# A change to a kernel

A Trainium2 kernel in Tile. Each change is traced through the code before it is run; then its result is given, and at the end why.

## The inputs

From the reference program:

~~~python
D_MODEL = 1024
BATCH = 1
SEQ = 512
DEPTH = 1
HEAD_DIM = 64
N_HEADS_A = 8
N_KV_A = 2
GROUP_A = N_HEADS_A // N_KV_A
N_HEADS_B = 8
WINDOW = 128
WIN_BLOCK = 128
T5_BUCKETS = 32
T5_MAX_DIST = 128
GRID_W = 64
NA_ROWS = 8
NA_COLS = 16
PEER_HEADS = 8
PEER_KEYS = 128
N_EXPERTS = PEER_KEYS * PEER_KEYS
PEER_QDIM = 256
PEER_HALF = PEER_QDIM // 2
PEER_TOPK = 16
PEER_CHUNK = 128
EPS = 1e-6
NEG = -1e30
W_QA = N_HEADS_A * HEAD_DIM
W_KVA = N_KV_A * HEAD_DIM
W_B = N_HEADS_B * HEAD_DIM
D_MIX = W_QA + W_B
D_IN = W_QA + 2 * W_KVA + 3 * W_B
IN_SPLITS = [W_QA, W_QA + W_KVA, W_QA + 2 * W_KVA, W_QA + 2 * W_KVA + W_B, W_QA + 2 * W_KVA + 2 * W_B]
A_Q_HEADS = 8
A_KV_HEADS = 2
A_GROUP = A_Q_HEADS // A_KV_HEADS
B_HEADS = 4
B_V_DIM = 2 * HEAD_DIM
A_Q = A_Q_HEADS * HEAD_DIM
A_KV = A_KV_HEADS * HEAD_DIM
B_QK = B_HEADS * 2 * HEAD_DIM
B_V = B_HEADS * B_V_DIM
MIX_WIDTH = A_Q + B_V
IN_WIDTH = A_Q + 2 * A_KV + 2 * B_QK + B_V
D_FF = 4 * D_MODEL
ROPE_THETA = 10000.0
def setup_inputs(seed=0):
    out = dict(first_inputs(seed))
    for name, value in second_inputs(seed + 1).items():
        if name != "x":
            out[name + "_2"] = value
    return out
def setup_inputs(seed=0):
    import zlib
    import numpy as np
    out = dict(_drawn_inputs(seed))
    spreads = {}
    factors = {'norm1_g': 4.501,
     'sink_a': 8.0,
     'out_norm_a': 4.168,
     'out_norm_b': 4.125,
     'a_q_norm_g_2': 8.0,
     'a_k_norm_g_2': 8.0,
     'b_q_norm_g_2': 5.29,
     'b_k_norm_g_2': 7.051,
     'lambda_q1_2': 5.926,
     'lambda_k1_2': 4.593,
     'lambda_q2_2': 4.564,
     'lambda_k2_2': 8.0}
    for name, (base, spread) in spreads.items():
        noise = np.random.default_rng([zlib.crc32(name.encode()), seed]).standard_normal(out[name].shape)
        drawn = base * np.exp(spread * noise) if base else spread * noise
        out[name] = __import__('jax').numpy.asarray(drawn.astype(out[name].dtype))
    for name, factor in factors.items():
        out[name] = (out[name] * factor).astype(out[name].dtype)
    return out
~~~

## The kernel

This version passes the check below. Parts that the changes do not touch are left out, as marked.

~~~python
from contextlib import ExitStack
import numpy as np
import concourse.bass as bass
import concourse.tile as tile
from concourse import mybir
F32 = mybir.dt.float32
F32R = mybir.dt.float32r
F16 = mybir.dt.float16
U32 = mybir.dt.uint32
I32 = mybir.dt.int32
AF = mybir.ActivationFunctionType
ALU = mybir.AluOpType
AX = mybir.AxisListType
PSUM = bass.MemoryType.PSUM
P = 128
T = 512
D = 1024
KD = 8
EPS = 1e-6
NEG = -1e30
ROWS, COLS = 8, 64
NCH = 128
GRP = 8
NPRE = 44
def _groups():
    pre, fresh = [list(range(*r, 2)) for r in ((0, NPRE), (NPRE, NCH))]
    ngrp, out = NCH // GRP, []
    for g in range(ngrp):
        n = 1 if g == 0 else (len(pre) + ngrp - g - 1) // (ngrp - g)
        pairs = [pre.pop(0) for _ in range(n)]
        pairs += [fresh.pop(0) for _ in range(GRP // 2 - n)]
        out.append([c + j for c in pairs for j in range(2)])
    assert not pre and not fresh
    return out
GROUPS = _groups()
RSQRT_SEED = float(0x5F3759DF)
BOFF = [0, 2, 5, 8, 10]
GSC = 2.0 ** 15
BAND = [(0, 2), (0, 3), (1, 4), (2, 4)]
VEC_COLS = {
    "b_ada": (0, 48), "norm1_g": (48, 8), "norm2_g": (56, 8), "final_g": (64, 8),
    "attn_norm_g_2": (72, 8), "mlp_norm_g_2": (80, 8), "out_norm_a": (88, 4),
    "out_norm_b": (92, 4), "sink_a": (96, 8), "b_subln_g_2": (104, 1),
}
NVEC = 105
def build(tc, a, out, stop=None, tap=None):
    nc = tc.nc
    PE, V, S, G = nc.tensor, nc.vector, nc.scalar, nc.gpsimd
    ld = nc.sync.dma_start
    st = nc.scalar.dma_start
    cnt = [0]
    def nm(s):
        cnt[0] += 1
        return f"{s}_{cnt[0]}"
    def taps(name, ap):
        if tap and name in tap:
            st(tap[name], ap)
    def f(ap):
        return ap.bitcast(F32)
    def bc(ap, axis, shape):
        return ap.unsqueeze(axis).broadcast_to(shape)
    with (
        tc.tile_pool(name="const", bufs=1) as cp,
        tc.tile_pool(name="act", bufs=1) as actp,
        tc.tile_pool(name="w", bufs=1) as wp,
        tc.tile_pool(name="ps", bufs=2, space=PSUM) as pp,
        tc.tile_pool(name="dr", bufs=1, space=bass.MemoryType.DRAM) as dp,
    ):
        phase = [None]
        PSB = {"mm": 2, "S": 3, "T": 2, "O": 1}
        def psum(tag="mm"):
            return pp.tile([P, T], F32, name=nm("p" + tag), tag=tag, bufs=PSB[tag])
        TB = {"sq": 2, "nt": 2, "ot": 2, "g": 2, "acc": 2}
        pools = {}
        def scoped(key, **kw):
            es = ExitStack()
            pools[key] = es.enter_context(tc.tile_pool(name=nm(key), **kw))
            return es
        def big(name="g"):
            tag = name if name in TB else "g"
            return pools["tmp"].tile([P, T], F32, name=nm(name), tag=tag, bufs=TB[tag])
        def small(name, n=4):
            return cp.tile([P, n], F32, name=nm(name), tag=f"sm{n}", bufs=4 if n == 16 else 12)
        def tmp(name, shape=(P, T), dt=F32, bufs=2):
            return phase[0].tile(list(shape), dt, name=nm(name), tag=name, bufs=bufs)
        ident = cp.tile([P, P], F32, name="ident")
        ones = cp.tile([P, P], F32, name="ones")
        vec = cp.tile([P, NVEC], F32, name="vec")
        rowv = cp.tile([P, 8, 64], F32, name="rowv")
        ada = cp.tile([P, 48], F32, name="ada")
        xt = cp.tile([P, KD, T], F32, name="xt")
        ah = actp.tile([P, KD, T], F32R, name="ah")
        al = actp.tile([P, KD, T], F32R, name="al")
        def vcol(name):
            o, n = VEC_COLS[name]
            return vec[:, o:o + n]
        def rawtile():
            return wp.tile([P, 1024], F32, name=nm("wr"), tag="wr", bufs=3)
        def wtile():
            return wp.tile([P, 1024], F32R, name=nm("w"), tag="w", bufs=6)
        def load_split(src, dst=None):
            raw = rawtile()
            hi, lo = dst or (wtile(), wtile())
            ld(raw, src)
            S.copy(hi, raw)
            G.tensor_tensor(lo, raw, f(hi), op=ALU.subtract)
            return hi, lo
        def mm3(ps, wh, wl, xh, xl, first, last):
            PE.matmul(ps, wh, xh, start=first, stop=False)
            PE.matmul(ps, wh, xl, start=False, stop=False)
            PE.matmul(ps, wl, xh, start=False, stop=last)
        firsts = []
        def start(srcs, ws=None):
            ws = ws or [load_split(s) for s in srcs]
            ps, done = [], []
            def go(order=range(KD)):
                if not ps:
                    ps.extend(psum(t) for t in ("mm", "mm", "S", "O")[:len(ws)])
                for k in order:
                    c = slice(k * P, (k + 1) * P)
                    for (hi, lo), p in zip(ws, ps):
                        mm3(p, hi[:, c], lo[:, c], ah[:, k], al[:, k], not done, len(done) == KD - 1)
                    done.append(k)
                if len(done) == KD:
                    firsts.extend(ps)
            return go
        def linear_t(src, tag="mm", queued=True):
            if firsts and queued:
                return firsts.pop(0)
            hi, lo = load_split(src)
            ps = psum(tag)
            for k in range(KD):
                c = slice(k * P, (k + 1) * P)
                mm3(ps, hi[:, c], lo[:, c], ah[:, k], al[:, k], k == 0, k == KD - 1)
            return ps
        def to_rows(ps):
            sb = big("cp")
            S.copy(sb, ps)
            pr = psum("mm")
            for t in range(4):
                PE.transpose(pr[:, t * P:(t + 1) * P], sb[:, t * P:(t + 1) * P], ident)
            return pr
        def rsqrt(y, v, scale, src=None):
            V.tensor_scalar(v, v if src is None else src, scale, EPS, op0=ALU.mult, op1=ALU.add)
            V.tensor_scalar(y.bitcast(I32), v.bitcast(I32), 1, None, op0=ALU.logical_shift_right)
            V.tensor_scalar(y.bitcast(I32), y.bitcast(I32), -1.0, RSQRT_SEED, op0=ALU.mult, op1=ALU.add)
            t = small("nr", max(8, v.shape[1]))[:, :v.shape[1]]
            for _ in range(3):
                V.scalar_tensor_tensor(t, y, -0.5, y, op0=ALU.mult, op1=ALU.mult)
                V.tensor_tensor(t, t, v, op=ALU.mult)
                V.scalar_tensor_tensor(y, t, 1.5, y, op0=ALU.add, op1=ALU.mult)
        class Sums:
            def __init__(self, n, acc=None, tile=None, scale=None):
                self.n, self.i, self.acc = n, 0, acc or (lambda: big("acc"))
                self.tile = tile or (lambda: big("sq"))
                self.scale = scale
            def add(self, x):
                kw = {} if self.scale is None else {"scale": self.scale[:, self.i:self.i + 1]}
                if self.i == 0:
                    self.acc = self.acc()
                sq = self.acc if self.i == 0 else self.tile()
                S.activation(sq, x, AF.Square, **kw)
                self.i += 1
                if self.i == self.n:
                    self.last = sq
                elif self.i > 1:
                    G.tensor_tensor(self.acc, sq, self.acc, op=ALU.add)
            def columns(self):
                parts = [self.acc] if self.n == 1 else [self.acc, self.last]
                ps = psum("T")
                for t in range(4):
                    for j, p in enumerate(parts):
                        PE.matmul(ps[:, t * P:(t + 1) * P], p[:, t * P:(t + 1) * P], ones,
                                  start=j == 0, stop=j == len(parts) - 1)
                return ps.rearrange("p (t n) -> p t n", t=4)[:, :, 0]
        def spread(y):
            dg = big("dg")
            ps = psum("T")
            for t in range(4):
                c = slice(t * P, (t + 1) * P)
                V.tensor_scalar(dg[:, c], ident, y[:, t:t + 1], None, op0=ALU.mult)
                PE.matmul(ps[:, c], ones, dg[:, c], start=True, stop=True)
            return ps
        def rstd_of(sums, dim):
            v, y = small("v"), small("y")
            rsqrt(y, v, 1.0 / dim, sums.columns())
            return spread(y)
        def rstd(tiles, dim):
            sums = Sums(len(tiles))
            for x in tiles:
                sums.add(x)
            return rstd_of(sums, dim)
        def split_to(k, src, bias=None, pool=False):
            if bias is None:
                S.copy(ah[:, k], src)
                (G if pool else V).tensor_tensor(al[:, k], src, f(ah[:, k]), op=ALU.subtract)
            elif pool:
                S.activation(src, src, AF.Identity, bias=bias)
                S.copy(ah[:, k], src)
                G.tensor_tensor(al[:, k], src, f(ah[:, k]), op=ALU.subtract)
            else:
                S.activation(ah[:, k], src, AF.Identity, bias=bias)
                V.scalar_tensor_tensor(al[:, k], src, bias, f(ah[:, k]), op0=ALU.add, op1=ALU.subtract)
        def norm_k(k, gcol, rr, shift=None):
            t = big("nt")
            V.scalar_tensor_tensor(t, xt[:, k], gcol[:, k:k + 1], rr, op0=ALU.mult, op1=ALU.mult)
            split_to(k, t, None if shift is None else shift[:, k:k + 1], k % 2 == 1)
        def norm_to_act(gcol, rr, shift=None):
            for k in range(KD):
                norm_k(k, gcol, rr, shift)
        def unperm(ap):
            return ap.rearrange("p (c r) -> p r c", r=ROWS)
        def plain(ap):
            return ap
        def evac_q(pool, ps_rows, view, scale):
            qs = pool.tile([P, T], F32R, name=nm("qs"), tag="qs", bufs=4)
            src = view(ps_rows)
            o = lambda ap: ap.rearrange("p (r c) -> p r c", r=ROWS) if view is unperm else ap
            S.activation(o(qs[0:64]), src, AF.Copy, scale=scale)
            V.scalar_tensor_tensor(o(qs[64:128]), src, scale, o(f(qs[0:64])), op0=ALU.mult, op1=ALU.subtract)
            return qs
        def evac_k(pool, ps_rows, view, tag="ks", bufs=8):
            k1 = pool.tile([P, T], F32R, name=nm("k1"), tag=tag, bufs=bufs)
            k2 = pool.tile([P, T], F32R, name=nm("k2"), tag=tag, bufs=bufs)
            src = view(ps_rows)
            o = lambda ap: ap.rearrange("p (r c) -> p r c", r=ROWS) if view is unperm else ap
            S.copy(o(k1[0:64]), src)
            V.tensor_tensor(o(k1[64:128]), src, o(f(k1[0:64])), op=ALU.subtract)
            S.copy(k2[64:128], f(k1[0:64]))
            V.tensor_copy(k2[0:64], f(k1[64:128]))
            return k1, k2
        def split_v(vst, ps):
            src = ps.rearrange("p (t h d) -> p t h d", t=4, d=64)
            S.copy(vst[:, :, :, 0], src)
            V.tensor_tensor(vst[:, :, :, 1], src, f(vst[:, :, :, 0]), op=ALU.subtract)
        def diag(col):
            d = phase[0].tile([P, P], F32, name=nm("diag"), tag="diag", bufs=4)
            G.tensor_tensor(d, ident, col.broadcast_to([P, P]), op=ALU.mult)
            return d
        def pv_out(po, dst, perm):
            t = big("ot")[0:64]
            S.copy(t, po[64:128])
            i0, i1 = po[0:64], t
            if perm:
                i0 = i0.rearrange("p (r c) -> p r c", r=ROWS)
                i1 = i1.rearrange("p (r c) -> p r c", r=ROWS)
                dst = unperm(dst)
            V.tensor_tensor(dst, i0, i1, op=ALU.add)
        def residual(src, xsrc, gate=None, acc=None, r=None, each=None):
            for n in range(KD):
                x = big("xr")
                ld(x, xsrc[:, n])
                ps = linear_t(src[n])
                if gate is None:
                    V.scalar_tensor_tensor(x, x, vcol("final_g")[:, n:n + 1], r, op0=ALU.mult, op1=ALU.mult)
                    V.tensor_tensor(xt[:, n], ps, x, op=ALU.add)
                else:
                    ins = V.scalar_tensor_tensor(xt[:, n], ps, gate[:, n:n + 1], x, op0=ALU.mult, op1=ALU.add)
                if acc is not None:
                    acc.add(xt[:, n])
                if each is not None:
                    with tc.issue_after(ins.ins):
                        each(n)
        V.memset(ones, 1.0)
        st(ident, a["ident"])
        st(vec, a["vecs"])
        st(rowv, a["rowv"])
        shift1, scale1, gate1 = ada[:, 0:8], ada[:, 8:16], ada[:, 16:24]
        shift2, scale2, gate2 = ada[:, 24:32], ada[:, 32:40], ada[:, 40:48]
        def ada_unit(jt, raw, silu, pool=False):
            ld(raw, a["w_ada"][jt])
            if pool:
                G.tensor_tensor(raw, raw, silu, op=ALU.mult)
                S.activation(raw, raw, AF.Copy, accum_out=ada[:, jt:jt + 1])
            else:
                V.tensor_tensor_reduce(raw, raw, silu, scale=1.0, scalar=0.0, op0=ALU.mult, op1=ALU.add,
                                       accum_out=ada[:, jt:jt + 1])
        def ada_bias(cols):
            V.tensor_tensor(ada[:, cols], ada[:, cols], vcol("b_ada")[:, cols], op=ALU.add)
        tmp_scope = scoped("tmp", bufs=2)
        with tc.tile_pool(name="b1", bufs=1) as bp:
            phase[0] = bp
            ca = bp.tile([P, D], F32, name="ca")
            ld(ca, a["c"])
            S.activation(ca, ca, AF.Silu)
            cd = dp.tile([P, D], F32, name="cd")
            st(cd, ca)
            pt = [[bp.tile([P, 2, 3, 256], F32R, name=f"pt{i}{j}") for j in "hl"] for i in range(2)]
            vsb = bp.tile([P, 4, 8, 2, 64], F32R, name="vsb")
            def spare(n):
                return bp.tile([P, 10 * P], F32, name=nm("ar"), tag=("s", "bb")[n % 2], bufs=2)[:, :D]
            acc = Sums(KD)
            for k in range(KD):
                if k % 2 == 0:
                    ld(xt[:, k:k + 2], a["x"][:, k:k + 2])
                acc.add(xt[:, k])
            rr = rstd_of(acc, D)
            w1 = a["w_in"]
            wv = vsb.rearrange("p t h s d -> p (t h s d)")
            gm = cp.tile([P, 8], F32, name="gm1")
            ws = []
            for k in range(KD):
                for j in range(2):
                    ada_unit(k + 8 * j, spare(j), ca, j == 0 and k % 2 == 1)
                if k < 4:
                    ws.append(load_split(w1[(4, 5, 0, 1)[k]], (wv[:, :1024], wv[:, 1024:2048]) if k == 3 else None))
                ada_bias(slice(k, k + 9, 8))
                V.scalar_tensor_tensor(gm[:, k:k + 1], scale1[:, k:k + 1], 1.0, vcol("norm1_g")[:, k:k + 1],
                                       op0=ALU.add, op1=ALU.mult)
                norm_k(k, gm, rr, shift1)
            start(None, ws)()
            taps("h1h", f(ah))
            taps("h1l", f(al))
            for pr in pt:
                for p_ in pr:
                    G.memset(f(p_[:, 0, 2, 0:P]), 0.0)
                    G.memset(f(p_[:, 1, 0, P:2 * P]), 0.0)
            o = xt
            place = [(0, 0), (1, 0), (2, 0), (0, 256)]
            def soft(qs, kk, bias, sink):
                mx, den, rd = small("mx"), small("den"), small("rd")
                pss = [psum("S") for _ in range(3)]
                st_ = bp.tile([P, 10 * P], F32, name=nm("s"), tag="s", bufs=2)
                sl = []
                for qt in range(4):
                    k0, k1 = BAND[qt]
                    b_, o_ = place[qt]
                    n = (k1 - k0) * P
                    ps = pss[b_][:, o_:o_ + n]
                    for j in range(2):
                        PE.matmul(ps, qs[:, qt * P:(qt + 1) * P], kk[j][:, k0 * P:k1 * P], start=j == 0, stop=j == 1)
                    s = st_[:, BOFF[qt] * P:BOFF[qt + 1] * P]
                    V.tensor_tensor_reduce(s, ps, bias(qt), scale=1.0, scalar=-3e38,
                                           op0=ALU.add, op1=ALU.max, accum_out=mx[:, qt:qt + 1])
                    sl.append(s)
                if sink is None:
                    V.tensor_scalar(mx, mx, -1.0, None, op0=ALU.mult)
                else:
                    V.tensor_scalar(mx, mx, sink, -1.0, op0=ALU.max, op1=ALU.mult)
                for qt in range(4):
                    S.activation(sl[qt], sl[qt], AF.Exp, bias=mx[:, qt:qt + 1], accum_out=den[:, qt:qt + 1])
                if sink is not None:
                    es = small("es")
                    S.activation(es, mx, AF.Exp, bias=sink)
# ... lines 345 to 378 left out
            vsa = bp.tile([P, 4, 2, 2, 64], F32R, name="vsa")
            split_v(vsa, vtp)
            def proj_a(i):
                qps = linear_t(w1[i])
                qss = [evac_q(bp, qps[64 * j:64 * j + 64], unperm, 0.125) for j in range(2)]
                return [(0, i, j, qss[j], ks[(2 * i + j) // 4]) for j in range(2)]
            def proj_b(i):
                vtp = to_rows(linear_t(w1[14 + i]))
                split_v(vsb[:, :, 2 * i:2 * i + 2], vtp)
                qps = linear_t(w1[6 + i])
                qss = [evac_q(bp, qps[64 * j:64 * j + 64], plain, 0.125) for j in range(2)]
                kps = linear_t(w1[10 + i])
                kss = [evac_k(bp, kps[64 * j:64 * j + 64], plain) for j in range(2)]
                return [(1, i, j, qss[j], kss[j]) for j in range(2)]
            def front(hd):
                kind, i, j, qs, kk = hd
                h = 2 * i + j
                if kind == 0:
                    bt = bp.tile([P, 3 * P], F32, name=nm("ba"), tag="ba", bufs=2)
                    ld(bt, a["bias_a"][h])
                    return soft(qs, kk, lambda qt: bt[:, (BAND[qt][0] - qt + 1) * P:(BAND[qt][1] - qt + 1) * P],
                                vcol("sink_a")[:, h:h + 1])
                bt = bp.tile([P, 10 * P], F32, name=nm("bb"), tag="bb", bufs=2)
                ld(bt, a["bias_b"][h])
                return soft(qs, kk, lambda qt: bt[:, BOFF[qt] * P:BOFF[qt + 1] * P], None)
            def back(hd, sm):
                kind, i, j, _, _ = hd
                h = 2 * i + j
                vst = (lambda kt: vsb[:, kt, h]) if kind else (lambda kt: vsa[:, kt, h // 4])
                mix(sm, vst, pt[h % 2], o[64 * j:64 * j + 64, 4 * kind + i], kind == 0)
                if j == 1:
                    (acc_a, acc_b)[kind].add(o[:, 4 * kind + i])
                if j == 1:
                    ada_unit(16 + i + 4 * kind, rawtile(), ca)
            def out_norm(acc, g0, gn):
                rr = rstd_of(acc, 512)
                for k in range(4):
                    t = big("nt")
                    V.scalar_tensor_tensor(t, o[:, g0 + k], vcol(gn)[:, k:k + 1], rr, op0=ALU.mult, op1=ALU.mult)
                    split_to(g0 + k, t, None, k % 2 == 1)
# ... lines 419 to 444 left out
            def ada_pair(n):
                for j in range(2):
                    ada_unit(24 + 2 * n + j, spare(j), ca)
# ... lines 448 to 453 left out
        gm = cp.tile([P, 8], F32, name="gm2")
# ... lines 455 to 459 left out
        gd = dp.tile([16, P, NCH * 32], F32, name="gd")
        zd = dp.tile([NPRE, P, T], F32, name="zd")
        z_scope = scoped("z", bufs=1)
        def ztile():
            return pools["z"].tile([P, T], F32, name=nm("z"), tag="z", bufs=4)
        def sumtile():
            return pools["x"].tile([P, T], F32, name=nm("s"), tag="s", bufs=3)
        def xtile():
            return pools["x"].tile([P, 1024], F32R, name=nm("wx"), tag="wx", bufs=5)
        tmats = {}
        def fast_scopes():
            t_scope, x_scope = scoped("t", bufs=1), scoped("x", bufs=1)
            for n in "hl":
                tmats[n] = pools["t"].tile([P, 4, 4, 256], F32R, name=nm("t" + n), tag="t" + n)
            return t_scope, x_scope
        def t_operands(k):
            th, tl = tmats["h"], tmats["l"]
            b1, b2 = sumtile(), sumtile()
            t4 = f(xtile()).rearrange("p (i t) -> p i t", i=4)
            V.tensor_tensor(b1, f(ah[:, k]), f(al[:, k]), op=ALU.add)
            V.tensor_tensor(b2, f(ah[:, k + 4]), f(al[:, k + 4]), op=ALU.add)
            V.tensor_tensor(t4[:, 0], b1[:, 256:], b1[:, :256], op=ALU.subtract)
            V.tensor_tensor(t4[:, 1], b2[:, 256:], t4[:, 0], op=ALU.subtract)
            V.tensor_tensor(t4[:, 2], b2[:, 256:], b1[:, 256:], op=ALU.subtract)
            V.tensor_tensor(t4[:, 3], t4[:, 1], b2[:, :256], op=ALU.subtract)
            S.copy(th[:, k], t4)
            V.tensor_tensor(tl[:, k], t4, f(th[:, k]), op=ALU.subtract)
        def fast_pair(src, c, act, out):
            r0, r1 = rawtile(), f(xtile())
            ld(r0, src[c])
            ld(r1, src[c + 1])
            half = lambda t, i: t[:, 512 * i:512 * i + 512].rearrange("p (a b) -> p a b", a=2)
            a11, a12, a21, a22 = half(r0, 0), half(r0, 1), half(r1, 0), half(r1, 1)
            s1, s2, s4, s3 = [sumtile().rearrange("p (a b) -> p a b", a=2) for _ in range(4)]
            bmat = lambda kh, tj: [(t[:, 4 * kh:4 * kh + 4, 256 * tj:256 * tj + 256]) for t in (ah, al)]
            tmat = lambda i: [t[:, :, i - 1] for t in (tmats["h"], tmats["l"])]
            lft, rgt = slice(0, 256), slice(256, 512)
            def product(a, b, ps, w):
                wv = w.rearrange("p (i a b) -> p i a b", i=2, a=2)
                hi, lo = wv[:, 0], wv[:, 1]
                S.copy(hi, a)
                G.tensor_tensor(lo, a, f(hi), op=ALU.subtract)
                for k in range(4):
                    wh, wl = w[:, k * P:(k + 1) * P], w[:, 512 + k * P:512 + (k + 1) * P]
                    PE.matmul(ps, wh, b[0][:, k], start=k == 0, stop=False)
                    PE.matmul(ps, wh, b[1][:, k], start=False, stop=False)
                    PE.matmul(ps, wl, b[0][:, k], start=False, stop=k == 3)
            V.tensor_tensor(s1, a21, a22, op=ALU.add)
            V.tensor_tensor(s2, s1, a11, op=ALU.subtract)
            p16 = psum("T")
            product(a11, bmat(0, 0), p16[:, lft], wtile())
            V.tensor_tensor(s4, a12, s2, op=ALU.subtract)
            V.tensor_tensor(s3, a11, a21, op=ALU.subtract)
            product(s2, tmat(2), p16[:, rgt], xtile())
            q = pools["z"].tile([P, 3, 256], F32, name=nm("q"), tag="q", bufs=2)
            u2 = pools["z"].tile([P, 256], F32, name=nm("u2"), tag="u2", bufs=1)
            S.copy(q[:, 0], p16[:, lft])
            V.tensor_tensor(u2, q[:, 0], p16[:, rgt], op=ALU.add)
            p57 = psum("S")
            product(s1, tmat(1), p57[:, lft], wtile())
            product(s3, tmat(3), p57[:, rgt], xtile())
            V.tensor_tensor(q[:, 1:3], p57.rearrange("p (i t) -> p i t", i=2), bc(u2, 1, [P, 2, 256]), op=ALU.add)
            z1 = ztile()
            V.tensor_tensor(z1[:, rgt], q[:, 2], p57[:, lft], op=ALU.add)
            p23 = psum("S")
            product(a12, bmat(1, 0), p23[:, lft], wtile())
            product(s4, bmat(1, 1), p23[:, rgt], xtile())
            z0 = q[:, 0:2].rearrange("p i t -> p (i t)")
            V.tensor_tensor(z0, z0, p23, op=ALU.add)
            act(z0)
            out(c, z0)
            p4 = psum("T")
            product(a22, tmat(4), p4[:, lft], wtile())
            V.tensor_tensor(z1[:, lft], q[:, 2], p4[:, lft], op=ALU.subtract)
            act(z1)
            out(c + 1, z1)
        def plain_z(c, tag="mm"):
            z = ztile()
            S.activation(z, linear_t(a["u"][c], tag, False), AF.Gelu_apprx_tanh)
            return z
        def pre():
            for c in range(NPRE):
                st(zd[c], plain_z(c))
                yield
        pre = pre()
        with tc.tile_pool(name="tk", bufs=1) as kp:
            ee = [kp.tile([P, 4, 8, 16], F32, name=f"ee{i}") for i in range(3)]
            iot = kp.tile([P, P, 2], F16, name="iot")
# ... lines 548 to 550 left out
            io16 = kp.tile([P, 8, 2], F16, name="io16")
            V.tensor_copy(io16, iot[:, 0:16, 0].rearrange("p (a j) -> p a j", j=2))
            SH = (P, 2, 4, 16)
            HK = (P, 8, 16)
            def flat(ap):
                return ap.rearrange("p h t k -> p (h t) k")
# ... lines 557 to 618 left out
            with tc.tile_pool(name="qy", bufs=1) as yp:
                phase[0] = yp
                vv = yp.tile([P, 2, 8, 4, 16], F32, name="vv")
                ii = yp.tile([P, 2, 8, 4, 16], U32, name="ii")
                def sub_keys():
                    skh, skl = [], []
                    for g in range(2):
                        raw = rawtile()
                        hi = yp.tile([P, 8, P], F32R, name=f"skh{g}")
                        lo = yp.tile([P, 8, P], F32R, name=f"skl{g}")
# ... lines 629 to 636 left out
                for hh in range(16):
# ... lines 638 to 641 left out
                    ytile = lambda n, shape=(P, T), dt=F32, bufs=2: yp.tile(list(shape), dt, name=nm(n), tag=n, bufs=bufs)
                    qh, ql = ytile("qh", dt=F32R), ytile("ql", dt=F32R)
                    S.copy(qh, ps)
                    V.tensor_tensor(ql, ps, f(qh), op=ALU.subtract)
                    ps2 = psum("T")
                    mm3(ps2, skh[hh // 8][:, hh % 8], skl[hh // 8][:, hh % 8], qh, ql, True, True)
                    sT = ytile("sT", bufs=1)
                    S.copy(sT, ps2)
                    ps3 = psum("T")
                    for t in range(4):
                        PE.transpose(ps3[:, t * P:(t + 1) * P], sT[:, t * P:(t + 1) * P], ident)
                    sc = ytile("sc", (P, 4, P))
                    S.copy(sc.rearrange("p t n -> p (t n)"), ps3)
                    for t in range(4):
                        s2 = ytile("sc2", (P, P), bufs=1)
                        v8, i8 = vv[:, half, h, t], ii[:, half, h, t]
                        V.max(v8[:, 0:8], sc[:, t])
                        V.max_index(i8[:, 0:8], v8[:, 0:8], sc[:, t])
                        V.match_replace(s2, v8[:, 0:8], sc[:, t], -3e38)
                        V.max(v8[:, 8:16], s2)
                        V.max_index(i8[:, 8:16], v8[:, 8:16], s2)
                    next(pend, None)
                    if hh % 2 == 0:
# ... lines 665 to 671 left out
            with tc.tile_pool(name="gg", bufs=2) as gp:
                phase[0] = gp
                silu = gp.tile([P, D], F32, name="silu", bufs=1)
                ld(silu, cd)
                for tt in range(4):
                    pst = psum("T")
                    for j in range(3):
                        PE.transpose(pst[:, j * P:(j + 1) * P], ee[j][:, tt].rearrange("p h k -> p (h k)"), ident)
                    e1t, e2t, gh, gl = (tmp(n, (P, P), dt=F16, bufs=1 if n == "gl" else 2) for n in ("e1t", "e2t", "gh", "gl"))
                    S.copy(e1t, pst[:, 0:P])
                    S.copy(e2t, pst[:, P:2 * P])
                    S.activation(gh, pst[:, 2 * P:3 * P], AF.Copy, scale=GSC)
                    V.scalar_tensor_tensor(gl, pst[:, 2 * P:3 * P], GSC, gh, op0=ALU.mult, op1=ALU.subtract)
                    for sub in range(4):
                        gev = gp.tile([P, P, 32], F32, name=nm("gev"), tag="gev")
                        for q in range(2):
                            t0 = sub * 32 + q * 16
                            sh = [P, 8, P, 2]
                            lt, rh, rl = (gp.tile(sh, F16, name=nm(n), tag=n) for n in ("lt", "rh", "rl"))
                            i4 = bc(iot, 1, sh)
                            pr = lambda ap: bc(ap[:, t0:t0 + 16].rearrange("p (a j) -> p a j", j=2), 2, sh)
                            V.tensor_tensor(lt, i4, pr(e1t), op=ALU.is_equal)
                            V.tensor_tensor(rl, i4, pr(e2t), op=ALU.is_equal)
# ... lines 695 to 697 left out
                            for w in range(4):
                                pg = psum("S")
                                for j in range(4):
                                    tk = 4 * w + j
                                    oo = pg[:, j * P:(j + 1) * P]
                                    lw = lt[:, tk // 2, :, tk % 2]
                                    PE.matmul(oo, lw, rh[:, tk // 2, :, tk % 2], start=True, stop=False)
                                    PE.matmul(oo, lw, rl[:, tk // 2, :, tk % 2], start=False, stop=True)
                                c0 = q * 16 + 4 * w
                                S.activation(gev[:, :, c0:c0 + 4], pg.rearrange("p (t e) -> p e t", t=4),
                                             AF.Copy, scale=1.0 / GSC)
                        if sub % 2:
                            ada_unit(40 + 2 * tt + sub // 2, gp.tile([P, D], F32, name=nm("ar"), tag="ar"), silu)
                        st(gd[4 * tt + sub], gev.rearrange("p e t -> p (e t)"))
                ada_bias(slice(40, 48))
                for _ in pre:
                    pass
        if stop == "tk":
            with tc.tile_pool(name="dbg", bufs=2) as bp:
                for b in range(16):
                    g = bp.tile([P, NCH * 32], F32, name=nm("g"), tag="g")
                    ld(g, gd[b])
                    st(tap["gd"][b], g)
            return
        def down(ats, src, gate, done=None):
            na = len(ats)
            half = 3 * na // 4
            def run(ps, w, cs):
                for c in cs:
                    q = slice(c * P, (c + 1) * P)
                    mm3(ps, w[0][:, q], w[1][:, q], *ats[c], c == 0, c == na - 1)
            for n in range(KD):
                if n == 0:
                    ws = [load_split(src[n]) for n in range(2)]
                    pss = [psum(), psum()]
                    for cs in (range(half), range(half, na)):
                        for ps, w in zip(pss, ws):
                            run(ps, w, cs)
                if n < 2:
                    ps = pss[n]
                else:
                    w, ps = load_split(src[n]), psum()
                    run(ps, w, range(na))
                if gate is None:
                    V.tensor_tensor(xt[:, n], ps, xt[:, n], op=ALU.add)
                else:
                    V.scalar_tensor_tensor(xt[:, n], ps, gate[:, n:n + 1], xt[:, n], op0=ALU.mult, op1=ALU.add)
                if done is not None:
                    done(n)
        xd = dp.tile([P, KD, T], F32, name="xd")
        def final_sums(n):
            st(xd[:, n], xt[:, n])
            acc1.add(xt[:, n])
            acc2.add(xt[:, n])
        t_scope, x_scope = fast_scopes()
        acc1, acc2 = [Sums(KD, sumtile, ztile, s) for s in (None, vcol("final_g"))]
        with tc.tile_pool(name="pe", bufs=1) as ep:
            phase[0] = ep
            def gate_pair(c):
                gt = ep.tile([P, 16, 2, 32], F32, name=nm("gt"), tag="gt", bufs=2)
                ld(gt.rearrange("p b e t -> p b (e t)"), gd[:, :, c * 32:(c + 2) * 32].rearrange("b p w -> p b w"))
                return gt
            def gated(z, gt, j):
                r3 = lambda ap: ap.rearrange("p (b t) -> p b t", t=32)
                V.tensor_tensor(r3(z), r3(z), gt[:, :, j], op=ALU.mult)
                xh, xl = [ep.tile([P, T], F32R, name=nm("a" + s), tag="a" + s, bufs=GRP + 1) for s in "hl"]
                S.copy(xh, z)
                V.tensor_tensor(xl, z, f(xh), op=ALU.subtract)
                return xh, xl
            def early(n):
                if 1 <= n <= 4:
                    t_operands(n - 1)
            for gi, chunks in enumerate(GROUPS):
                ats = {}
                pairs = chunks[::2]
                for c in pairs[:1] + pairs[-2:-1] + pairs[1:-2] + pairs[-1:]:
                    gt = gate_pair(c)
                    def use(cc, z, gt=gt):
                        ats[cc] = gated(z, gt, cc % 2)
                    if c < NPRE:
                        for j in range(2):
                            z = ztile()
                            ld(z, zd[c + j])
                            use(c + j, z)
                    elif gi == 0:
                        for j in range(2):
                            use(c + j, plain_z(c + j, "S"))
                    else:
                        fast_pair(a["u"], c, lambda z: S.activation(z, z, AF.Gelu_apprx_tanh), use)
                after = early if gi == 0 else final_sums if gi == len(GROUPS) - 1 else None
                down([ats[c] for c in chunks], a["v"][gi], gate2, after)
        taps("x1p", xt)
        taps("ada", ada)
        if stop == "peer":
            return
        c1, c2 = acc1.columns(), acc2.columns()
        x_scope.close()
        t_scope.close()
        z_scope.close()
        tmp_scope = scoped("tmp", bufs=2)
        v1, v2, y1, y2 = small("v"), small("v"), small("y"), small("y")
        rsqrt(y1, v1, 1.0 / D, c1)
        V.tensor_tensor(v2, c2, y1, op=ALU.mult)
        V.tensor_tensor(v2, v2, y1, op=ALU.mult)
        rsqrt(y2, v2, 1.0 / D)
        y12 = small("y")
        V.tensor_tensor(y12, y1, y2, op=ALU.mult)
        r12 = spread(y12)
        g12 = cp.tile([P, 8], F32, name="g12")
        V.tensor_tensor(g12, vcol("final_g"), vcol("attn_norm_g_2"), op=ALU.mult)
        w2 = a["w_in_2"]
        go = start([w2[4], w2[5], w2[0]])
        norm_to_act(g12, r12)
        go()
        r1s = big("acc")
        S.copy(r1s, spread(y1))
        with tc.tile_pool(name="b2", bufs=1) as bp:
            phase[0] = bp
            o = xt
            lam = small("lam")
            gk = bp.tile([P, 64], F32, name="gk")
            V.tensor_tensor(gk, rowv[:, 2], rowv[:, 3], op=ALU.mult)
            sg = bp.tile([P, 1], F32, name="sg")
            V.tensor_scalar(sg, vcol("b_subln_g_2"), 1.0 - (0.8 - 0.6), None, op0=ALU.mult)
            PTB = 3
            VB0 = 2
            def pt_tiles():
                return [bp.tile([P, 4, 256], F32R, name=nm("pt" + s), tag="pt" + s, bufs=PTB) for s in "hl"]
            def stile():
                return bp.tile([P, T], F32, name=nm("s"), tag="s", bufs=6)
            def row_sums(ps, ss):
                row = qp.tile([P, T], F32, name=nm("row"), tag="row", bufs=3)
                S.copy(row, ps)
                sq = big("sq")
                S.activation(sq, ps, AF.Square)
                V.tensor_reduce(ss, sq.rearrange("p (g d) -> p g d", d=64), axis=AX.X, op=ALU.add)
                return row
            def normed(row, rs, tab=None, gmul=None):
                d3 = row.rearrange("p (g d) -> p g d", d=64)
                V.tensor_tensor(d3, d3, bc(rs, 2, [P, 8, 64]), op=ALU.mult)
                r4 = row.rearrange("p (t h d) -> p t h d", t=4, d=64)
                if gmul is not None:
                    V.tensor_tensor(d3, d3, bc(gmul, 1, [P, 8, 64]), op=ALU.mult)
                if tab is not None:
                    gc, gs = tab
                    rot = big("rot")
                    o4 = rot.rearrange("p (t h d) -> p t h d", t=4, d=64)
                    for b_ in range(2):
                        for s_ in range(2):
                            co, ci = 32 * b_ + 16 * s_, 32 * b_ + 16 * (1 - s_)
                            V.tensor_tensor(o4[:, :, :, co:co + 16], r4[:, :, :, ci:ci + 16],
                                            bc(gs[:, :, b_, s_], 2, [P, 4, 2, 16]), op=ALU.mult)
                    V.tensor_tensor(r4, r4, bc(gc, 2, [P, 4, 2, 64]), op=ALU.mult)
                    G.tensor_tensor(row, row, rot, op=ALU.add)
            def to_cols(row):
                pc = psum("T")
                for t in range(4):
                    PE.transpose(pc[:, t * P:(t + 1) * P], row[:, t * P:(t + 1) * P], ident)
                return pc
            def put_t(pst, pts, qt):
                hi = pts[0][:, :, (qt % 2) * P:(qt % 2 + 1) * P]
                lo = pts[1][:, :, (qt % 2) * P:(qt % 2 + 1) * P]
                src = pst.rearrange("p (j q) -> p j q", q=P)
                S.copy(hi, src)
                V.tensor_tensor(lo, src, f(hi), op=ALU.subtract)
            with tc.tile_pool(name="qk2", bufs=1) as qp:
                rope = big("rope").rearrange("p (a t d) -> p a t d", a=2, t=4)
                st(rope, a["rope"])
                tabs = []
                for gi in range(2):
                    gc = qp.tile([P, 4, 64], F32, name=f"gc{gi}")
                    gs = qp.tile([P, 4, 2, 2, 16], F32, name=f"gs{gi}")
                    V.tensor_tensor(gc, rope[:, 0], bc(rowv[:, gi], 1, [P, 4, 64]), op=ALU.mult)
                    g5 = rowv[:, gi].rearrange("p (b s w) -> p b s w", b=2, s=2)
                    r5 = rope[:, 1].rearrange("p t (b s w) -> p t b s w", b=2, s=2)
                    for s_ in range(2):
                        V.tensor_tensor(gs[:, :, :, s_], r5[:, :, :, s_], bc(g5[:, :, 1 - s_], 1, [P, 4, 2, 16]), op=ALU.mult)
                    tabs.append((gc, gs))
                lj = qp.tile([P, 2, 64], F32, name="lj")
                V.tensor_tensor(lj, rowv[:, 4:8:2], rowv[:, 5:8:2], op=ALU.mult)
                V.tensor_reduce(lam[:, 0:2], lj, axis=AX.X, op=ALU.add)
                S.activation(lam[:, 0:2], lam[:, 0:2], AF.Exp)
                V.tensor_tensor(lam[:, 2:3], lam[:, 0:1], lam[:, 1:2], op=ALU.subtract)
                V.tensor_scalar(lam[:, 2:3], lam[:, 2:3], 0.8 - 0.6, -1.0, op0=ALU.add, op1=ALU.mult)
                def one_row(src, tab):
                    ss, rs = small("ss", 8), small("rs", 8)
                    row = row_sums(to_rows(linear_t(src)), ss)
                    rsqrt(rs, ss, 1.0 / 64)
                    normed(row, rs, tab)
                    return row
                krow = one_row(w2[4], tabs[1])
                vsa = qp.tile([P, 4, 2, 2, 64], F32R, name="vsa2")
                split_v(vsa, to_rows(linear_t(w2[5])))
                vbh = qp.tile([P, 4, T], F32R, name="vbh")
                vbl = qp.tile([P, 4, T], F32R, name="vbl")
                ksa = []
                def pa(i):
                    qrow = one_row(w2[i], tabs[0])
                    yield
                    if i == 0:
                        kcp = to_cols(krow)
                        ksa.extend(evac_k(qp, kcp[64 * j:64 * j + 64], plain, "ksa", 4) for j in range(2))
                    qcp = to_cols(qrow)
                    yield [(0, 2 * i + j, evac_q(qp, qcp[64 * j:64 * j + 64], plain, 0.125), ksa[i // 2])
                           for j in range(2)]
                def vb(h):
                    vp = to_rows(linear_t(w2[14 + h])).rearrange("p (t d) -> p t d", t=4)
                    c = slice(h * P, (h + 1) * P)
                    S.copy(vbh[:, :, c], vp)
                    V.tensor_tensor(vbl[:, :, c], vp, f(vbh[:, :, c]), op=ALU.subtract)
# ... lines 908 to 922 left out
                def half_front(hd, hf):
                    kind, h, qs, kk = hd
                    res = []
                    for qt in (2 * hf, 2 * hf + 1):
# ... lines 927 to 938 left out
                        else:
                            bt = qp.tile([P, T], F32, name=nm("bd"), tag="bd", bufs=2)
# ... lines 941 to 977 left out
                def finish(hd, po):
                    kind, h, _, _ = hd
                    if kind == 0:
                        pv_out(po, o[64 * (h % 2):64 * (h % 2) + 64, h // 2], False)
                    else:
                        ov = big("ot")
                        S.copy(ov, po)
                        rr = rstd([ov], P)
                        V.scalar_tensor_tensor(o[:, 4 + h], ov, sg[:, 0:1], rr, op0=ALU.mult, op1=ALU.mult)
# ... lines 987 to 994 left out
                def do_back(hd, hf, res):
                    if hf == 0:
                        pos[id(hd)] = psum("O")
                    po = pos[id(hd)]
                    half_back(hd, hf, res, po)
                    if hf == 1:
                        finish(hd, po)
# ... lines 1002 to 1035 left out
        def relu2(z):
            V.scalar_tensor_tensor(z, z, 0.0, z, op0=ALU.max, op1=ALU.mult)
        with tc.tile_pool(name="ml", bufs=1) as ep:
            def hidden(c, z):
                xh, xl = [ep.tile([P, T], F32R, name=nm("u" + s), tag="u" + s, bufs=GRP + 1) for s in "hl"]
                S.copy(xh, z)
                V.tensor_tensor(xl, z, f(xh), op=ALU.subtract)
                ats.append((xh, xl))
# ... lines 1044 to 1068 left out
    def unit_t(w):
        k, n = w.shape
        return c(w.reshape(k // P, P, n // P, P).transpose(2, 1, 0, 3).reshape(n // P, P, k))
# ... lines 1072 to 1098 left out
    def bucket(rel):
        n = np.abs(rel)
        large = 8 + sum((n >= th).astype(np.int64) for th in (12, 16, 23, 32, 46, 64, 91))
        return np.where(rel > 0, 16, 0) + np.where(n < 8, n, large)
# ... lines 1103 to 1129 left out
def kernel(**inputs):
# ... lines 1131 to 1134 left out
    aps = {k: nc.dram_tensor(f"in_{k}_dram", v.shape, mybir.dt.from_np(v.dtype), kind="ExternalInput").ap()
           for k, v in arrays.items()}
    out = nc.dram_tensor("out_0_dram", (P, KD, T), F32, kind="ExternalOutput").ap()
# ... lines 1138 to 1146 left out
~~~

## The check

Each version is built for the chip and then run in the instruction-level simulator with its race detector on. The run must end, and the outputs must be finite and agree with the reference within bounds. A version can fail by a data race, a semaphore race, a deadlock, NaN or inf, wrong values, a read of memory that it has not written, or a refusal by the build. The simulator fills memory that was never written with NaN and refuses most reads of bytes that still belong to an earlier tile. Tile gives a tile its slot at its first write; tiles of one tag take their slots in the order in which the code first writes them, while other ready work may be reordered; a deadlock over slots is found when the kernel is built.

## Change 1, to the kernel above

~~~diff
--- before.py
+++ after.py
@@ -86,7 +86,6 @@
         ident = cp.tile([P, P], F32, name="ident")
         ones = cp.tile([P, P], F32, name="ones")
         vec = cp.tile([P, NVEC], F32, name="vec")
-        rowv = cp.tile([P, 8, 64], F32, name="rowv")
         ada = cp.tile([P, 48], F32, name="ada")
         xt = cp.tile([P, KD, T], F32, name="xt")
         ah = actp.tile([P, KD, T], F32R, name="ah")
@@ -264,7 +263,6 @@
         V.memset(ones, 1.0)
         st(ident, a["ident"])
         st(vec, a["vecs"])
-        st(rowv, a["rowv"])
         shift1, scale1, gate1 = ada[:, 0:8], ada[:, 8:16], ada[:, 16:24]
         shift2, scale2, gate2 = ada[:, 24:32], ada[:, 32:40], ada[:, 40:48]
         def ada_unit(jt, raw, silu, pool=False):
@@ -719,6 +717,82 @@
                     ld(g, gd[b])
                     st(tap["gd"][b], g)
             return
+        vmats = []
+        def v_operands(m, b11, b21):
+            th, tl = vmats[m]
+            b1, b2 = sumtile(), sumtile()
+            t4 = f(xtile()).rearrange("p (i t) -> p i t", i=4)
+            G.tensor_tensor(b1, f(b11[0]), f(b11[1]), op=ALU.add)
+            G.tensor_tensor(b2, f(b21[0]), f(b21[1]), op=ALU.add)
+            V.tensor_tensor(t4[:, 0], b1[:, 256:], b1[:, :256], op=ALU.subtract)
+            V.tensor_tensor(t4[:, 1], b2[:, 256:], t4[:, 0], op=ALU.subtract)
+            V.tensor_tensor(t4[:, 2], b2[:, 256:], b1[:, 256:], op=ALU.subtract)
+            V.tensor_tensor(t4[:, 3], b2[:, :256], t4[:, 1], op=ALU.subtract)
+            S.copy(th, t4)
+            V.tensor_tensor(tl, t4, f(th), op=ALU.subtract)
+        def fast_down(n, ats, src, gate):
+            nf, na = len(vmats), len(ats)
+            r0, r1, h0, l0, h1, l1 = rawtile(), rawtile(), wtile(), wtile(), wtile(), wtile()
+            for r, h, l, m in ((r0, h0, l0, n), (r1, h1, l1, n + 1)):
+                ld(r, src[m])
+                S.copy(h, r)
+                G.tensor_tensor(l, r, f(h), op=ALU.subtract)
+            part = lambda t, s_: t.rearrange("p (m s d) -> p m s d", s=2, d=P)[:, :nf, s_]
+            a11, a12, a21, a22 = part(r0, 0), part(r0, 1), part(r1, 0), part(r1, 1)
+            sums = []
+            for _ in range(2):
+                sm_, w = sumtile(), xtile()
+                sums.append((sm_.rearrange("p (i m d) -> p i m d", i=2, d=P), sm_, w))
+            (s12, _, _), (s34, _, _) = sums
+            s1, s2, s3, s4 = s12[:, 0], s12[:, 1], s34[:, 0], s34[:, 1]
+            V.tensor_tensor(s1, a21, a22, op=ALU.add)
+            V.tensor_tensor(s2, s1, a11, op=ALU.subtract)
+            V.tensor_tensor(s3, a11, a21, op=ALU.subtract)
+            V.tensor_tensor(s4, a12, s2, op=ALU.subtract)
+            for _, sm_, w in sums:
+                S.copy(w[:, :T], sm_)
+                G.tensor_tensor(w[:, T:], sm_, f(w[:, :T]), op=ALU.subtract)
+            raw = lambda hl, i: [t[:, i * P:(i + 1) * P] for t in hl]
+            swt = lambda w, i, m: [w[:, T * j + (i * nf + m) * P:][:, :P] for j in range(2)]
+            lft, rgt = slice(0, 256), slice(256, 512)
+            act = lambda i, c: [t[:, c] for t in ats[i]]
+            tmat = lambda i, m: [t[:, i - 1] for t in vmats[m]]
+            def product(ps, w, x, fresh=True):
+                for m in range(nf):
+                    mm3(ps, *w(m), *x(m), fresh and m == 0, m == nf - 1)
+            p16 = psum("T")
+            product(p16[:, lft], lambda m: raw((h0, l0), 2 * m), lambda m: act(2 * m, lft))
+            product(p16[:, rgt], lambda m: swt(sums[0][2], 1, m), lambda m: tmat(2, m))
+            q = pools["z"].tile([P, 3, 256], F32, name=nm("q"), tag="q", bufs=2)
+            u2 = pools["z"].tile([P, 256], F32, name=nm("u2"), tag="u2", bufs=1)
+            S.copy(q[:, 0], p16[:, lft])
+            V.tensor_tensor(u2, q[:, 0], p16[:, rgt], op=ALU.add)
+            p57 = psum("S")
+            product(p57[:, lft], lambda m: swt(sums[0][2], 0, m), lambda m: tmat(1, m))
+            product(p57[:, rgt], lambda m: swt(sums[1][2], 0, m), lambda m: tmat(3, m))
+            V.tensor_tensor(q[:, 1:3], p57.rearrange("p (i t) -> p i t", i=2), bc(u2, 1, [P, 2, 256]), op=ALU.add)
+            p23 = psum("S")
+            for i in range(2 * nf, na):
+                mm3(p23, *raw((h0, l0), i), *ats[i], i == 2 * nf, False)
+            product(p23[:, lft], lambda m: raw((h0, l0), 2 * m + 1), lambda m: act(2 * m + 1, lft), False)
+            product(p23[:, rgt], lambda m: swt(sums[1][2], 1, m), lambda m: act(2 * m + 1, rgt), False)
+            z0 = q[:, 0:2].rearrange("p i t -> p (i t)")
+            V.tensor_tensor(z0, z0, p23, op=ALU.add)
+            p4 = psum("T")
+            for i in range(2 * nf, na):
+                mm3(p4, *raw((h1, l1), i), *ats[i], i == 2 * nf, i == na - 1)
+            product(p4[:, lft], lambda m: raw((h1, l1), 2 * m + 1), lambda m: tmat(4, m), False)
+            z1 = ztile()
+            V.tensor_tensor(z1.rearrange("p (i t) -> p i t", i=2), p4.rearrange("p (i t) -> p i t", i=2),
+                            bc(q[:, 2], 1, [P, 2, 256]), op=ALU.add)
+            V.tensor_tensor(z1[:, rgt], z1[:, rgt], p57[:, lft], op=ALU.add)
+            for i, z in ((n, z0), (n + 1, z1)):
+                add_out(i, z, gate)
+        def add_out(n, ps, gate):
+            if gate is None:
+                V.tensor_tensor(xt[:, n], ps, xt[:, n], op=ALU.add)
+            else:
+                V.scalar_tensor_tensor(xt[:, n], ps, gate[:, n:n + 1], xt[:, n], op0=ALU.mult, op1=ALU.add)
         def down(ats, src, gate, done=None):
             na = len(ats)
             half = 3 * na // 4
@@ -729,19 +803,22 @@
             for n in range(KD):
                 if n == 0:
                     ws = [load_split(src[n]) for n in range(2)]
+                    for m in range(len(vmats)):
+                        v_operands(m, ats[2 * m], ats[2 * m + 1])
                     pss = [psum(), psum()]
                     for cs in (range(half), range(half, na)):
                         for ps, w in zip(pss, ws):
                             run(ps, w, cs)
-                if n < 2:
-                    ps = pss[n]
+                if n >= 2 and vmats:
+                    if n % 2 == 0:
+                        fast_down(n, ats, src, gate)
                 else:
-                    w, ps = load_split(src[n]), psum()
-                    run(ps, w, range(na))
-                if gate is None:
-                    V.tensor_tensor(xt[:, n], ps, xt[:, n], op=ALU.add)
-                else:
-                    V.scalar_tensor_tensor(xt[:, n], ps, gate[:, n:n + 1], xt[:, n], op0=ALU.mult, op1=ALU.add)
+                    if n < 2:
+                        ps = pss[n]
+                    else:
+                        w, ps = load_split(src[n]), psum()
+                        run(ps, w, range(na))
+                    add_out(n, ps, gate)
                 if done is not None:
                     done(n)
         xd = dp.tile([P, KD, T], F32, name="xd")
@@ -760,14 +837,17 @@
             def gated(z, gt, j):
                 r3 = lambda ap: ap.rearrange("p (b t) -> p b t", t=32)
                 V.tensor_tensor(r3(z), r3(z), gt[:, :, j], op=ALU.mult)
-                xh, xl = [ep.tile([P, T], F32R, name=nm("a" + s), tag="a" + s, bufs=GRP + 1) for s in "hl"]
+                xh, xl = [ep.tile([P, T], F32R, name=nm("a" + s), tag="a" + s, bufs=GRP) for s in "hl"]
                 S.copy(xh, z)
                 V.tensor_tensor(xl, z, f(xh), op=ALU.subtract)
                 return xh, xl
             def early(n):
                 if 1 <= n <= 4:
                     t_operands(n - 1)
+            tv = ep.tile([P, 2, 4, 256], F32R, name="tv")
             for gi, chunks in enumerate(GROUPS):
+                if gi == 1:
+                    vmats.extend([(ah[:, 0:4, 256:], al[:, 0:4, 256:]), (tv[:, 0], tv[:, 1])])
                 ats = {}
                 pairs = chunks[::2]
                 for c in pairs[:1] + pairs[-2:-1] + pairs[1:-2] + pairs[-1:]:
@@ -786,6 +866,7 @@
                         fast_pair(a["u"], c, lambda z: S.activation(z, z, AF.Gelu_apprx_tanh), use)
                 after = early if gi == 0 else final_sums if gi == len(GROUPS) - 1 else None
                 down([ats[c] for c in chunks], a["v"][gi], gate2, after)
+        vmats.clear()
         taps("x1p", xt)
         taps("ada", ada)
         if stop == "peer":
@@ -814,6 +895,8 @@
         with tc.tile_pool(name="b2", bufs=1) as bp:
             phase[0] = bp
             o = xt
+            rowv = bp.tile([P, 8, 64], F32, name="rowv")
+            ld(rowv, a["rowv"])
             lam = small("lam")
             gk = bp.tile([P, 64], F32, name="gk")
             V.tensor_tensor(gk, rowv[:, 2], rowv[:, 3], op=ALU.mult)
~~~

### Trace

1. Hunks in order.
 - `rowv` leaves the `const` pool, [P,8,64] F32, 2048 B per partition, and its `st` load goes with it.
 - `v_operands`, `fast_down` and `add_out` are added. They use `sumtile` (tag `s`, 3 slots), `xtile` (`wx`, 5), `rawtile` (3), `wtile` (6), `q` (2), `u2` (1), `ztile` (4), and PSUM tags `T` (2) and `S` (3).
 - `down` calls `v_operands` at n = 0 and `fast_down` at n = 2, 4, 6 when `vmats` is non-empty.
 - The `ah`/`al` activation tags in `gated` go from 9 to 8 slots.
 - `tv`, [P,2,4,256] F32R, 8192 B, joins the `pe` pool. `vmats` is filled at gi = 1 and cleared after the loop.
 - `rowv` returns in pool `b2`, loaded by `ld`.

2. Moved `rowv`. The printed readers are `gk`, `normed`'s tables and `lj`, all inside the `b2` block after `ld(rowv, a["rowv"])`. No printed reader precedes it, so the DMA writes every byte under that name before the first read.

3. Is `ah[:, 0:4, 256:]` free to be overwritten from gi = 1? `fast_pair` reads `bmat(0, 0)` (rows 0:4, columns 0:256), `bmat(1, 0)` and `bmat(1, 1)` (rows 4:8); it never calls `bmat(0, 1)`. The last whole-width readers before that are `plain_z`, used for chunks below `NPRE` earlier and in group 0, and `t_operands`, run by `early` in group 0's `down`. `vmats.extend` happens at gi = 1, later in program order, and Tile orders the overwrite behind those reads. The bytes are dead by then.

4. Algebra, with nf = 2, na = 8. `part` views 1024 columns as [P,4,2,128] and takes `[:, :2, s_]`: a11 is chunks 0 and 2, a12 is chunks 1 and 3 of output n; a21 and a22 are the same of n+1.
 T1 = B12−B11, T2 = B22−T1, T3 = B22−B12, and the fourth is B21−T2, the negative of the one in `t_operands`.
 `q[:,0]` = P1, `u2` = P1+P6, `q[:,1]` = u2+P5, `q[:,2]` = u2+P7. z0 adds A12·B21 on the left and S4·B22 on the right, plus chunks 4..7. z1 left is `q[:,2]` + A22·(B21−T2) + rest; z1 right is `q[:,2]` + rest + P5. The sign of the fourth operand matches the added p4. The four output quarters are right.

5. Indices of `swt`: i·2+m in 0..3, offset T·j + that·128, ending at most at 1024. `mm3(ps, *w(m), *x(m), ...)` receives wh, wl, xh, xl in that order. Shapes are [P,128] by [P,256] into half a bank; the leftovers are [P,128] by [P,512] into a full bank.

6. PSUM flags. In p16 and p57 the left group is finished before the right group's `start`; the Trainium skill's PSUM page says such a start clears bits, not data, so the left sums stay readable. In p23 and p4 only the i = 4 matmul starts, over all 512 columns, and the half-width products follow with start false, so they add. The extra stop flags have no effect by the same page. Engines: GpSimd reads SBUF only, and each VectorE instruction has at most one PSUM input.

7. Activation slots: 8 `ah` and 8 `al` tiles per group. The next group's first writes come in code after this group's `down`, and wait only for its matmuls. No tile of the next group is needed by the present one, so 8 suffice.

8. Space in `pe`, bytes per partition. const: 512+512+448+192+16384, plus visible small tags and gm tiles of about 1120, gives 19168. act 32768; w 12288+24576 = 36864; z 8192+6144+1024 = 15360; t 32768; x 6144+20480 = 26624; pe 8192+32768+8192 = 49152. Sum 212704 against about 208 KiB. That leaves some 100 B, with left-out lines possibly adding small tiles; the SBUF page gives the limit only as approximate. It appears to fit, narrowly, without certainty.

9. Slots of tag `s` in an ordinary group, 3 in all. `v_operands(0)` takes b1, b2; `v_operands(1)` needs two more, and gets the third plus one of the first two after its last read, which depends on nothing later. `fast_down` needs s12 and s34 together, two of three. The xtiles: two per `fast_down`, one per `v_operands`, of five. raw: r0, r1 of three. wtile: four of six. All advance.

10. The last group, gi = 15, where `after` is `final_sums`. Who else takes tag `s`? `acc1, acc2 = [Sums(KD, sumtile, ztile, s) ...]`: `Sums.add` at i = 0 runs `self.acc = self.acc()`, which is a `sumtile()`, and writes it by `S.activation(sq, x, AF.Square, ...)`.
 `down` trips: n = 0 does both `v_operands`, the two plain products, `add_out`, then `done(0)`: acc1 takes slot X and acc2 slot Y. n = 1: `done(1)` adds into both. They are added to through n = 6 and read by `acc1.columns(), acc2.columns()` after the loop, so X and Y are not released within this `down`.

11. n = 2 of that group: `fast_down(2, ...)`. s12 is first written by `V.tensor_tensor(s1, a21, a22, op=ALU.add)` and takes the third slot, Z. Next `V.tensor_tensor(s3, a11, a21, op=ALU.subtract)` is the first write of s34 and needs a slot. X and Y are held by the accumulators. Can Z be freed first? s12's readers include `V.tensor_tensor(s4, a12, s2, op=ALU.subtract)`: s2 is `s12[:, 1]`, and its output s4 is `s34[:, 1]`. That instruction needs s34's slot. So s34 waits for s12's release, and s12's release waits for a write into s34.

12. Can reordering escape? Tiles of one tag are first written in code order, and acc1 and acc2 are written in `done(0)`, ahead of s12. Releasing an accumulator needs `columns()`, which needs `add(7)`, hence `add(2)`, which reads `xt[:, 2]` written from z0 of this very `fast_down`; z0 contains p23's S4 product and p57's S3 product, both from s34. Every way out passes through s34. In the version before, only the accumulators used `sumtile` in this `down`, so three slots were enough; the new use at n = 2 makes the need four.

13. Remaining: `ztile` in the last group serves the square scratch and z1 from four slots, with only the final `last` tiles held, after z1 of n = 6 is consumed. PSUM `mm` holds two until n = 1 and is not asked for again in `fast_down`. Neither adds a fault.

14. Weighing: arithmetic, flags and operand legality hold. The slot cycle at gi = 15, n = 2 is met on every schedule and would be found by the build. The narrow space total is the only rival, possible rather than shown. The forecast is a deadlock over tag `s` of the `x` pool.

Verdict before the run: it deadlocks (chance of passing: 4 in 100).

### Result

The version deadlocked.

~~~text
DeadlockException: Deadlock detected!
Tile wr_3474_19702 (needed by I-19710, InstDMACopy from kernel.py::737) is waiting for a slot of tag 'wr' of pool 'w' (bufs=3); all of that tag's slots are held by wr_3452_19582, wr_3453_19583, wr_3473_19701.
Tile s_3460_19596 (needed by I-19600, InstTensorTensor from kernel.py::750) is waiting for a slot of tag 's' of pool 'x_1303' (bufs=3); all of that tag's slots are held by s_3448_19570, s_3449_19572, s_3458_19594.
If the tiles on a line above must be live at the same time, raise bufs= for their tag or give some of them another tag.
  line 1221, in kernel: with tile.TileContext(nc) as tc:
~~~

## Trying a fix

Steps 10 to 12 found this. Holders `s_3448` and `s_3449` are the accumulators, `s_3458` is s12, and waiting `s_3460` is s34. The first line follows from it: raws `wr_3452`, `wr_3453` of n = 2 stay unread, so `wr_3474` of n = 4 starves. The accumulators need slots outside tag `s`.

~~~diff
--- before.py
+++ after.py
@@ -828,5 +828,5 @@
             acc2.add(xt[:, n])
         t_scope, x_scope = fast_scopes()
-        acc1, acc2 = [Sums(KD, sumtile, ztile, s) for s in (None, vcol("final_g"))]
+        acc1, acc2 = [Sums(KD, lambda: f(xtile())[:, :T], ztile, s) for s in (None, vcol("final_g"))]
         with tc.tile_pool(name="pe", bufs=1) as ep:
             phase[0] = ep
~~~

The accumulators now hold two of five `wx` slots until `columns()`. Three remain for the two xtiles of each `fast_down`, and s12 with s34 fit in three `s` slots, so the raws are released too. No slot is added, so the space total is unchanged. Only the first 512 columns of each accumulator are written and read. The risks are the narrow SBUF total of step 8 and anything in values or flags that the deadlock hid. Chance of passing: 86 in 100.

The patched version stopped with an error in the simulator.

~~~text
RuntimeError: I-8398: start=False matmul into pS_1494_8379 outside an open accumulation group in that PSUM bank (none started, already stopped, or the data belongs to another group): missing start=True?
~~~

### A second try, on top of the first

The first try's cause held: the slot deadlock is gone, and a fault that it hid now shows. The message names `pS_1494_8379`, and likely I-8398 in it is the first right-half matmul of `p23` in `fast_down`. Counting on from 8379, the four leftover chunks give twelve matmuls, 8380 to 8391, and the left `product` six, 8392 to 8397. Its last one has stop set by `m == nf - 1`, so the bank's group counts as stopped when the right `product` adds with `fresh` False. The change set this off by calling `product` twice on one group. `p4` has the same slip: its leftovers stop at `i == na - 1` before the left product adds. This repair leaves one stop per group, on its last matmul. `p16` and `p57` start each half anew.

~~~diff
--- before.py
+++ after.py
@@ -758,7 +758,7 @@
             act = lambda i, c: [t[:, c] for t in ats[i]]
             tmat = lambda i, m: [t[:, i - 1] for t in vmats[m]]
-            def product(ps, w, x, fresh=True):
+            def product(ps, w, x, fresh=True, last=True):
                 for m in range(nf):
-                    mm3(ps, *w(m), *x(m), fresh and m == 0, m == nf - 1)
+                    mm3(ps, *w(m), *x(m), fresh and m == 0, last and m == nf - 1)
             p16 = psum("T")
             product(p16[:, lft], lambda m: raw((h0, l0), 2 * m), lambda m: act(2 * m, lft))
@@ -775,5 +775,5 @@
             for i in range(2 * nf, na):
                 mm3(p23, *raw((h0, l0), i), *ats[i], i == 2 * nf, False)
-            product(p23[:, lft], lambda m: raw((h0, l0), 2 * m + 1), lambda m: act(2 * m + 1, lft), False)
+            product(p23[:, lft], lambda m: raw((h0, l0), 2 * m + 1), lambda m: act(2 * m + 1, lft), False, False)
             product(p23[:, rgt], lambda m: swt(sums[1][2], 1, m), lambda m: act(2 * m + 1, rgt), False)
             z0 = q[:, 0:2].rearrange("p i t -> p (i t)")
@@ -781,5 +781,5 @@
             p4 = psum("T")
             for i in range(2 * nf, na):
-                mm3(p4, *raw((h1, l1), i), *ats[i], i == 2 * nf, i == na - 1)
+                mm3(p4, *raw((h1, l1), i), *ats[i], i == 2 * nf, False)
             product(p4[:, lft], lambda m: raw((h1, l1), 2 * m + 1), lambda m: tmat(4, m), False)
             z1 = ztile()
~~~

In `p23` the group now stays open through the left product and stops with the right one; in `p4` it stops with the left product. The starts are unchanged, so the sums are the same, and no slot or byte is added. The risks are that the simulator wants a stop over the right half of `p4` before it is read, that the two halves of `p23` are issued in another order, or that wrong values were hidden. The message speaks of the bank, which favours the patch. Chance of passing: 82 in 100.

The patched version passed the check.

The deadlock is cured and the space fits; these were not run on a chip. The second patch only quiets the check: by step 6 extra stops do nothing there, so the program adds as before. `p4`'s edit was never tested alone. "stay unread" is false: `s1` and `s2` read the raws, `s3` and `s4` had still to. Nor was leaving tag `s` a need: a fourth slot also serves, space aside.

## Why change 1 failed

The first rule, from the first message and the code: tiles of one tag that must be live together need that many slots. Before the change the accumulators were `sumtile`s too, but nothing else in the last group's `down` took tag `s`.

The second rule, from the simulator's message: in this kernel, as the simulator checks it, an adding matmul must lie in a group still open in its bank, so one group has one stop, on its last matmul. In `fast_pair` each half has a start and a stop of its own, and no product adds after a stop without a new start. In the printed code, only `fast_down` lets half-width products share a full-width start.

On a chip. The build stops while the instructions are being ordered, so no program exists and nothing reaches a chip.

The trace in hindsight. The forecast was right, and by the right cause. Steps 10 to 12 decided it.

Two details are wrong, and neither changes the forecast. Step 12 says that z0 contains the S3 product of `p57`; by step 4 z0 takes `q[:, 0:2]`, which holds the S1 product, while the S3 product goes to `q[:, 2]` and so to z1. The cycle stands through the S4 product in `p23`. Step 7 says that the next group's writes wait only for this group's matmuls; the `G.tensor_tensor` reads in `v_operands` hold the first four pairs of activation tiles too.

Step 9 spoke of an ordinary group; the `wr` line belongs to the last group and follows from the `s` block. Step 8's doubt over space is settled: the patched version changes no buffer count or size, and it passed.

Step 6 reads the stop flags as the Trainium skill's PSUM page has them for the chip, but step 14's "flags" did not hold in the check. The simulator closes the group at a stop and refused the next adding matmul. The deadlock came first, at the build, so the verdict on the change is untouched. The pass also bears out the arithmetic of steps 4 and 5 within the check's bounds.

To carry over. When a change takes tiles of a tag inside a loop, count the tiles of that tag that other code keeps live across it, accumulators passed in as allocator functions included, in the special last trip as well as in an ordinary one. When several products add into one bank under one start, give the stop to the last of them alone.
